# A change to a kernel

A Trainium2 kernel in raw Bass. Each change is traced through the code before it is run; then its result is given, and at the end why.

## The inputs

From the reference program:

~~~python
D_MODEL = 1024
BATCH = 1
SEQ = 256
DEPTH = 2
HEAD_DIM = 64
A_HEADS = 8
B_HEADS = 8
M_HEADS = 4
M_HEAD_DIM = 128
BRANCH_WIDTH = 512
N_BRANCH = 3
MOBA_BLOCK = 256
MOBA_TOPK = 3
IDX_HEADS = 8
IDX_DIM = 64
IDX_TOPK_MAX = 256
N_MEM = 256
ROPE_THETA = 500000.0
ROT_FRACTION = 4
Q_BLOCK = 128
RMS_EPS = 1e-6
IN_WIDTHS = (
    BRANCH_WIDTH, BRANCH_WIDTH, BRANCH_WIDTH, BRANCH_WIDTH,
    BRANCH_WIDTH, BRANCH_WIDTH, BRANCH_WIDTH, BRANCH_WIDTH,
    IDX_HEADS * IDX_DIM, IDX_DIM, IDX_HEADS,
    BRANCH_WIDTH, BRANCH_WIDTH,
    N_BRANCH * D_MODEL,
)
IN_COLS = sum(IN_WIDTHS)
GLA_HEADS = 4
GLA_WIDTH = GLA_HEADS * HEAD_DIM
GLA_GATE_RANK = 16
GLA_TAU = 16.0
GLA_CHUNK = 64
RWKV_HEADS = 4
RWKV_WIDTH = RWKV_HEADS * HEAD_DIM
RWKV_DECAY_RANK = 64
RWKV_ICLR_RANK = 64
RWKV_VRES_RANK = 32
RWKV_GATE_RANK = 160
RWKV_GN_EPS = 64e-5
NSA_HEADS = 8
NSA_KV_HEADS = 2
NSA_WIDTH = NSA_HEADS * HEAD_DIM
NSA_KV_WIDTH = NSA_KV_HEADS * HEAD_DIM
NSA_CMP_BLOCK = 32
def setup_inputs(seed=0):
    out = dict(first_inputs(seed))
    for name, value in second_inputs(seed + 1).items():
        if name != "x":
            out[name + "_2"] = value
    return out
def setup_inputs(seed=0):
    import zlib
    import numpy as np
    out = dict(_drawn_inputs(seed))
    spreads = {}
    factors = {'norm_g': 3.803,
     'mem_norm_g': 8.0,
     'final_g': 2.699,
     'gla_w_a2_2': 3.524,
     'gla_b_a_2': 8.0,
     'gla_ln_w_2': 7.358,
     'gla_ln_b_2': 8.0,
     'rwkv_mu_vres_2': 3.957,
     'rwkv_w2_2': 8.0,
     'rwkv_a0_2': 8.0,
     'rwkv_v0_2': 8.0,
     'rwkv_k_k_2': 40.163,
     'rwkv_k_a_2': 6.683,
     'rwkv_ln_w_2': 8.0,
     'rwkv_ln_b_2': 33.752,
     'nsa_pos_k_2': 64.0,
     'nsa_pos_v_2': 47.053}
    for name, (base, spread) in spreads.items():
        noise = np.random.default_rng([zlib.crc32(name.encode()), seed]).standard_normal(out[name].shape)
        drawn = base * np.exp(spread * noise) if base else spread * noise
        out[name] = jnp.asarray(drawn.astype(out[name].dtype))
    for name, factor in factors.items():
        out[name] = (out[name] * factor).astype(out[name].dtype)
    return out
~~~

## The kernel

This version passes the check below. Parts that the changes do not touch are left out, as marked.

~~~python
from contextlib import ExitStack
import numpy as np
import concourse.bass as bass
from concourse import mybir
P = 128
F32 = mybir.dt.float32
F32R = mybir.dt.float32r
ALU = mybir.AluOpType
ACT = mybir.ActivationFunctionType
AX_X = mybir.AxisListType.X
D = 1024
S = 256
NT = S // P
KC = D // P
DEPTH = 2
# ... lines 16 to 31 left out
SPLIT = 4
# ... lines 33 to 38 left out
    def at(self, k):
        return self.sem, self.base + k
# ... lines 41 to 55 left out
    def done(self, ins, signal=None):
        c = signal or self.chain
        ins.then_inc(c.sem, 1)
        c.n += 1
        self.open[c] = c.n
    def settle(self):
        for c, n in self.open.items():
            self.eng.wait_ge(c.sem, n)
        self.open = {}
class Weights:
    def __init__(self, ctx, nc, chip):
        self.nc, self.chip = nc, chip
        self.items, self.first, self.last = [], {}, {}
# ... lines 69 to 74 left out
    def add(self, layer, steps, sums, plain=()):
        for s, parts, last_use in steps:
            s = (layer, s)
            self.to[s] = sums(s[1])
            self.first[s] = len(self.items)
            for n, (src, nk, w) in enumerate(parts):
# ... lines 81 to 83 left out
                banks = self.to[s][0]
                self.items.append((src, nk, w, (banks, banks.index[layer, last_use]) if final else self.n_used))
# ... lines 86 to 89 left out
    def begin(self, s):
        return self.first[self.layer, s]
    def end(self, s):
        return self.last[self.layer, s]
    def wait_used(self, eng, i):
# ... lines 95 to 97 left out
        else:
            banks, use = last
            eng.wait_ge(banks.filled.sem, use + 1)
# ... lines 101 to 104 left out
    def part(self, i, lo):
        return self.chip.parts[:, self.kth[i] % SPLIT, lo]
# ... lines 107 to 117 left out
    def high(self, act, upto):
        while self.to_split < len(self.items) and self.to_split <= upto:
            i = self.to_split
            self.to_split += 1
            if i not in self.kth:
                continue
            k, (_, nk, w, _) = self.kth[i], self.items[i]
            if k >= SPLIT:
                self.wait_used(act, self.split_items[k - SPLIT])
            self.wait_landed(act, i)
            self.nc.scalar.copy(self.part(i, 0)[:, 0:nk, 0:w], self.raw(i)[:, 0:nk, 0:w]).then_inc(self.hi_ready.sem, 1)
# ... lines 129 to 134 left out
    def multiply(self, pe, s, n, hi, lo, tiles=range(NT), parts_in=None):
        banks, name, k0, opens, closes = self.to[self.layer, s]
# ... lines 137 to 147 left out
        for t in tiles:
            use = banks.at((name, t))
            b = banks.aps[use % len(banks.aps)]
            if n == 0 and opens:
                banks.fill_ahead(pe, (name, t), use - banks.filled.n)
# ... lines 153 to 160 left out
            if final:
                banks.full(ins)
# ... lines 163 to 174 left out
    def at(self, use, layer=None):
        return self.index[self.layer if layer is None else layer, use]
# ... lines 177 to 192 left out
    def wait_filled(self, eng, use, layer=None):
        eng.wait_ge(self.filled.sem, self.at(use, layer) + 1)
    def read(self, eng, use, layer=None):
        self.wait_filled(eng, use, layer)
        return self.aps[self.at(use, layer) % len(self.aps)]
    def taken(self, eng, use, layer=None):
        i, n = self.at(use, layer), len(self.aps)
        eng.wait_ge(self.emptied[i % n].sem, i // n + 1)
    def drained(self, eng, use, layer=None):
# ... lines 202 to 204 left out
    def empty(self, lane, ins, use, layer=None):
# ... lines 206 to 222 left out
class Places:
    def __init__(self, ctx, nc):
        self.ctx, self.nc, self.offset = ctx, nc, {}
    def __call__(self, name, shape):
        self.offset[name] = -(-self.nc.sbuf_base // 32) * 32
        return self.ctx.enter_context(self.nc.sbuf_tensor(name, shape, F32))
    def over(self, name, place, shape, skip=0):
        return self.nc.alloc_sbuf_tensor_at(name, shape, F32R, offset=self.offset[place] + 4 * skip)
class Chip:
    def __init__(self, ctx, nc):
        def sb(name, shape, dtype=F32):
            return ctx.enter_context(nc.sbuf_tensor(name, shape, dtype))
# ... lines 235 to 238 left out
        self.parts = sb("parts", [P, SPLIT, 2, 2, HALF], F32R)
# ... lines 240 to 242 left out
        self.ps = ctx.enter_context(nc.psum_tensor("ps", [P, 8, HALF], F32))
# ... lines 244 to 291 left out
def first_layers(ctx, nc, chip, A, W, PJ, TP, layers=DEPTH):
    with ExitStack() as place:
# ... lines 294 to 355 left out
        for l in range(layers):
# ... lines 357 to 360 left out
            if True:
# ... lines 362 to 527 left out
                def _(act):
                    lane = act_lane
                    if l == 0:
                        for i in range(4):
                            b = TP.read(act, ("mem", i))
                            lane.done(nc.scalar.copy(chip.memT[:, 2 * i:2 * i + 2, :], turned(b)), mem_cp)
                            W.high(act, min(i, 2))
                    else:
                        for n in range(1, 4):
                            W.high(act, W.begin(("mem", 0)) + n)
# ... lines 538 to 567 left out
                    def pace(s, n):
                        W.high(act, W.begin(s) + n + SPLIT - 1)
# ... lines 570 to 870 left out
STEPS2 = ([("in", j) for j in range(7)] + [("cmp", kv) for kv in range(2)]
          + [(k, j) for k in ("out_nsa", "out_mix") for j in range(2)]
          + [(k, j) for j in range(6) for k in ("gt", "up")] + [("dn", 0), ("dn", 1)])
def second_plan(A, W, PJ, NB_, CB, OB, DB, L, l):
    PJ.add(L, [(s, t) for s in STEPS2 if s[0] in ("gt", "up") or s[0] == "in" and s[1] not in (4, 5) for t in range(NT)])
    NB_.add(L, [(("in", j), t) for j in (4, 5) for t in range(NT)])
    CB.add(L, [("cmp", 1)])
# ... lines 878 to 894 left out
    OB.add(L, [(("out", j), t) for j in range(2) for t in range(NT)])
    DB.add(L, [(("dn", j), t) for j in range(2) for t in range(NT)])
    shared = {(k, j): (OB, ("out", j), k0, k0 > 0, k0 == 0) for k, k0 in (("out_nsa", 4), ("out_mix", 0)) for j in range(2)}
# ... lines 898 to 903 left out
    W.add(L, parts, lambda s: shared.get(s, (PJ, s, 0, True, True)), plain=[("cmp", 0), ("cmp", 1)])
def second_layers(ctx, nc, chip, A, out, W, PJ, TP, NB_, CB, XB, GB, ST, YB, BO, OB, DB, layers=DEPTH):
    with ExitStack() as place:
# ... lines 907 to 953 left out
        bn = sb("bn", [P, NT, 2, 6])
# ... lines 955 to 977 left out
        ev, before = {}, {}
        def E(name):
            if name not in ev:
                ev[name] = Count(ctx, nc, "e_" + name)
            return ev[name]
# ... lines 983 to 1001 left out
        for l in range(layers):
          L = DEPTH + l
          ctx.next_layer()
          for u in (PJ, TP, NB_, CB, XB, GB, ST, YB, BO, OB, DB, W):
              u.layer = L
          def ring_of(n):
              return XB if n < 3 else GB
          spare = [nc.alloc_sbuf_tensor_at(f"spare{l}_{n}", [P, 4 * HALF], F32,
                                           offset=chip.parts_at + 4 * 4 * HALF * ((W.kth[W.begin(("out_nsa", 0))] + n) % SPLIT))
                   for n in range(SPLIT)]
# ... lines 1012 to 1026 left out
          if True:
            block = Engines(nc)
            @block.sync
            def _(sp):
# ... lines 1031 to 1040 left out
                if l < layers - 1:
                    for t in range(NT):
                        for i in range(2):
                            OB.taken(sp, (("out", i), t))
# ... lines 1045 to 1054 left out
            def _(pe):
# ... lines 1056 to 1060 left out
                def product(s, hi, lo, apart=0, parts_in=lambda n: None, first=lambda n: None):
                    n_items = W.end(s) - W.begin(s) + 1
                    for n in range(n_items - apart):
                        first(n)
# ... lines 1065 to 1070 left out
                def turn_x(t, i):
# ... lines 1072 to 1074 left out
                    else:
                        DB.taken(pe, (("dn", i), t), L - 1)
# ... lines 1077 to 1257 left out
                def nsa(a):
                    if a < G2:
                        scores(a)
                    if 0 <= a - 1 < G2:
                        turn_p(a - 1)
                    if 0 <= a - 2 < G2:
                        values(a - 2)
# ... lines 1265 to 1321 left out
                def out_mix(j, n, t):
                    TP.taken(pe, ("y", t))
                    W.multiply(pe, ("out_mix", j), n, by_feature(OT), by_feature(x_lo), [t])
# ... lines 1325 to 1373 left out
                for j, extra in enumerate((in_step_1, in_step_2, in_step_3, in_step_4, in_step_5, in_step_6)):
                    product(("in", j + 1), by_feature(xT), by_feature(x_lo), first=extra)
                Rf = FT[:, F_R:F_R + 2, :]
                nsa(0)
# ... lines 1378 to 1403 left out
                nsa(1)
# ... lines 1405 to 1410 left out
                nsa(2)
# ... lines 1412 to 1418 left out
                head_sums("bn", "rkr")
                pe.wait_ge(*E("v_mixed").at(1))
                turn(("vt",), [FT[:, F_V + c, t * P:(t + 1) * P] for t in range(NT) for c in range(2)])
                nsa(3)
                turn_back(5)
                across(5)
                compressed()
                first_guess()
                inverse(5)
                compressed_kv()
                gla(2)
                nsa(4)
                for par in range(2):
                    XB.taken(pe, (("X", LEVELS - 1), par))
                b = TP.fill(pe, ("Q",))
                TP.drained(pe, ("W",))
                for u in range(8):
                    ins = pe.matmul(b[:, u * CH:(u + 1) * CH], TT[:, u, :], Wb[:, u, :], start=True, stop=True)
                TP.full(ins)
                for par in range(2):
                    b = XB.fill(pe, ("P", par))
                    for n in range(4):
                        c, t = n // 2, n % 2
                        ins = pe.matmul(b[:, n, :], BAt[:, t, 256 + c * P:256 + (c + 1) * P], TT[:, 4 * par + n, :],
                                        start=True, stop=True)
                    XB.full(ins)
                scores(5)
                for par in range(2):
                    if XB.at(("P", par)) % len(XB.aps) == 2:
                        XB.taken(pe, ("P", par))
                increment(0)
                turn_p(4)
                values(3)
                unknowns(1)
                increment(1)
                gla(3)
                from_state(1)
                unknowns(2)
                increment(2)
                block_scores()
                nsa(6)
                from_state(2)
                unknowns(3)
                gla(4)
                from_state(3)
                block_turn_p()
                nsa(7)
                gla(5)
                block_values(0)
                nsa(8)
                gla(6)
                block_values(1)
                nsa(9)
                for par in range(2):
                    GB.taken(pe, (("g", LEVELS), par))
                outputs(0)
                turn_n(0)
                nsa(10)
                nsa(11)
                outputs(1)
                nsa(12)
                out_nsa(0, [0])
                nsa(13)
                out_nsa(1, [0])
                turn_n(1)
                out_nsa(2, [0])
                out_nsa(0, [1])
                turn_y(0)
                out_nsa(1, [1])
                out_nsa(2, [1])
                out_nsa(3, [0, 1])
# ... lines 1490 to 1500 stand in the diff
                        turn(("x1", t, i), [x[:, t, (4 * i + c) * P:(4 * i + c + 1) * P] for c in range(4)])
                    for n in range(KC // 2):
                        W.multiply(pe, ("gt", 0), n, by_feature(xT), by_feature(x1_lo), [t], parts_in=(
                            lambda: pe.wait_ge(*E("x1_high").at(2 * t + n // 2 + 1)), lambda: TP.taken(pe, ("x1", t, n // 2))))
                def turn_acts(j):
                    c0, w = FCOLS[j]
                    PJ.drained(pe, (("up", j), 1))
                    for i in range(c0 // 256, (c0 + w) // 256):
                        turn(("a", i), [H[:, t, (2 * i + c) * P:(2 * i + c + 1) * P] for c in range(2) for t in range(NT)])
                for j in range(6):
                    if j >= 1:
                        product(("gt", j), by_feature(xT), by_feature(x1_lo))
                        turn_acts(j - 1)
                    product(("up", j), by_feature(xT), by_feature(x1_lo))
                turn_acts(5)
                turned_before = FC // 2 - 2
                TP.taken(pe, ("a", turned_before - 1))
                for j in range(2):
                    product(("dn", j), by_feature(aT), lambda k, t: H_lo[:, t, k * P:(k + 1) * P], apart=3 * j,
                            parts_in=lambda n: None if j or n < turned_before else (
                                lambda: pe.wait_ge(*E("a_high").at(n + 1)), lambda: TP.taken(pe, ("a", n))))
            @block.scalar
            def _(act):
                lane = act_lane
                sc = nc.scalar
                def x_high(t):
                    for i in range(2):
                        b = TP.read(act, ("x", t, i))
                        lane.done(sc.copy(xT[:, 4 * i:4 * i + 4, t * P:(t + 1) * P], b.rearrange("p (c n) -> p c n", c=4)), E("x_high"))
                i0 = W.begin(("in", 0))
                for n in range(1, 2 if l == 0 else 4):
                    W.high(act, i0 + n)
                x_high(0)
                if l == 0:
                    W.high(act, i0 + 3)
                else:
                    before["root"]()
                x_high(1)
                W.high(act, i0 + 3)
                if l == 0:
                    PJ.drained(act, (("out", 1), NT - 1), L - 1)
                    for t in range(NT):
                        lane.done(sc.activation(junk, x[:, t, :], ACT.Square, accum_out=fst[:, 0, t:t + 1]), E("fin_sq"))
                        lane.settle()
                    act.wait_ge(*E("fin_sc").at(1))
                    lane.done(sc.activation(fst[:, 2, :], fst[:, 1, :], ACT.Sqrt), E("fin_rt"))
                    act.wait_ge(*E("fin_rs").at(1))
                    for t in range(NT):
                        lane.done(sc.activation(x[:, t, :], chip.xg[:, t, :], ACT.Copy, scale=fst[:, 0, t:t + 1]), E("x_normed"))
                def casts(s, n):
                    W.high(act, W.begin(s) + n + SPLIT - 1)
                def pace(s, read=lambda: None):
                    for n in range(W.end(s) - W.begin(s) + 1):
                        casts(s, n)
                    read()
                def taken_in(out, b, t):
                    if l == 0:
                        return sc.activation(out, b, ACT.Copy, scale=fst[:, 0, t:t + 1])
                    return sc.copy(out, b)
                def take_in(j):
                    c0, w = COLS2[j]
                    for t in range(NT):
                        b = PJ.read(act, (("in", j), t))
                        if j == 6:
                            lane.done(taken_in(DD[1][:, t].rearrange("p (g a d) -> p g a d", g=2, a=2),
                                               b[:, 0:P].rearrange("p (g d) -> p g d", g=2).unsqueeze(2).to_broadcast([P, 2, 2, HD]), t))
                            PJ.empty(lane, taken_in(H[:, t, NVS:IN2], b[:, P:w], t), (("in", j), t))
                            continue
                        PJ.empty(lane, taken_in(H[:, t, c0:c0 + w], b[:, 0:w], t), (("in", j), t))
# ... lines 1570 to 1674 left out
                def nsa(a):
                    if 0 <= a - 1 < G2:
                        turned_p(a - 1)
                    if a < G2:
                        exps(a)
# ... lines 1680 to 1705 left out
                exps(1)
                kept(("kp", 0), KPt[:, 0])
                kept(("kp", 1), KPt[:, 1])
                decayed(2)
                turned_p(1)
                turned_back(4)
                across(4)
                exps(2)
                kept(("ba", 0), BAt[:, 0])
                kept(("ba", 1), BAt[:, 1])
                b = TP.read(act, ("vt",))
                TP.empty(lane, sc.copy(VT, both(b)), ("vt",))
                turned_p(2)
                turned_back(5)
                across(5)
                exps(3)
                kept(("W",), Wb.rearrange("p u d -> p (u d)"))
                decayed(3)
                turned_p(3)
                kept(("Q",), Qb.rearrange("p u d -> p (u d)"))
                for par in range(2):
                    r = slice(64 * par, 64 * par + 64)
                    b = XB.read(act, ("P", par))
                    XB.empty(lane, sc.copy(PTf[r, :, :].rearrange("p c s -> p (c s)"), b[r, :, :].rearrange("p u n -> p (u n)")), ("P", par))
                exps(4)
                for k, n in enumerate(("ln1_w_2", "ln1_b_2", "ln2_w_2", "ln2_b_2")):
                    act.dma_start(ln[:, k, :], A[n][l].partition_broadcast(P)).then_inc(E("ln_in").sem, 16)
                nsa(5)
                def state_decay(i):
                    ST.taken(act, ("D", i - 1))
                    for c in (2, 3, 0, 1):
                        lane.done(sc.activation(SP[(i + 1) % 2][:, c, :], SP[i % 2][:, c, :], ACT.Copy,
                                                scale=EP[:, c, i * CH + CH - 1:i * CH + CH]), E("decayed") if c == 1 else None)
                def between(i):
                    r = slice(64 * (i % 2), 64 * (i % 2) + 64)
                    b = TP.read(act, ("I", i))
                    TP.empty(lane, sc.copy(Y[r, i // 2, :], b[r, :]), ("I", i))
                state_decay(1)
                decayed(4)
                between(1)
                state_decay(2)
                nsa(6)
                act.wait_ge(*E("mxc").at(1))
                lane.done(sc.activation(spare[2][:, 0:256], spare[2][:, 0:256], ACT.Exp), E("pc_exp"))
                between(2)
                decayed(5)
                between(3)
                act.wait_ge(*E("bpt_full").at(1))
                lane.done(sc.copy(spare[2][:, 256:512], ptb[:, 0:S]), E("bpt"))
                def squares(t):
                    act.wait_ge(*E("centred").at(t + 1))
                    lane.done(sc.activation(CUM[:, 2 * t:2 * t + 2, :].rearrange("p m n -> p (m n)"), YB.read(act, ("Y", t)),
                                            ACT.Square), E("squared"))
                def n_high(t):
                    b = TP.read(act, ("n", t))
                    lane.done(sc.copy(OT[:, 4:8, t * P:(t + 1) * P], b.rearrange("p (c n) -> p c n", c=4)), E("n_high"))
                def deviation(t):
                    act.wait_ge(*E("var").at(t + 1))
                    eight = slice(8 * t, 8 * t + 8)
                    lane.done(sc.activation(st[:, 2, eight], st[:, 1, eight], ACT.Sqrt), E("sd"))
                first = W.begin(("out_nsa", 0))
                nsa(7)
                W.high(act, first)
                nsa(8)
                W.high(act, first + 1)
                nsa(9)
                BO.wait_filled(act, ("block", 1))
                W.high(act, first + 2)
                n_high(0)
# ... lines 1775 to 1782 stand in the diff
                    b = TP.read(act, ("y", t))
# ... lines 1784 to 1797 stand in the diff
                        act.wait_ge(E("lnv").sem, n + t + 1)
                        lane.done(sc.activation(mv[:, t, 1:2], mv[:, t, 1:2], ACT.Sqrt), E("lns"))
                    def x1_high(t):
                        for i in range(2):
                            b = TP.read(act, ("x1", t, i))
# ... lines 1803 to 1813 stand in the diff
                        before["root"] = lambda root=root: root(1)
                    if k == 0:
                        x1_high(1)
                        def turned_acts(j):
                            c0, w = FCOLS[j]
                            for i in range(c0 // 256, (c0 + w) // 256):
                                b = TP.read(act, ("a", i))
                                lane.done(sc.copy(aT[:, 2 * i:2 * i + 2, :], turned(b)), E("a_high"))
                        def sigmoids(j, tiles=range(NT)):
                            for t in tiles:
                                b = PJ.read(act, (("gt", j), t))
                                if j >= 1:
                                    PJ.drained(act, (("up", j - 1), t))
                                w = FCOLS[j][1]
                                lane.done(sc.activation(sg[:, t, 0:w], b[:, 0:w], ACT.Sigmoid), E("sig"))
                            if j >= 1:
                                turned_acts(j - 1)
                        sigmoids(0, [0])
                        for j in range(6):
                            pace(("gt", j), lambda: sigmoids(j, [1] if j == 0 else range(NT)))
                            pace(("up", j))
                        turned_acts(5)
                        pace(("dn", 0))
                        for i in range(W.begin(("dn", 1)), W.end(("dn", 1)) - 1):
                            W.high(act, i + SPLIT - 1)
            @block.vector
            def _(dve):
                lane = dve_lane
                v = nc.vector
                def tt(out, a, b, op, e=None, settle=True):
                    if settle:
                        lane.settle()
                    lane.done(v.tensor_tensor(out, a, b, op), e)
                def ts(out, a, s1, s2, o1, o2=None, e=None, settle=True):
                    if settle:
                        lane.settle()
                    ins = v.tensor_scalar(out, a, s1, s2, o1, o2) if o2 is not None else v.tensor_scalar(out, a, s1, None, o1)
                    lane.done(ins, e)
                def stt(out, a, s, b, o0, o1, e=None, settle=True):
                    if settle:
                        lane.settle()
                    lane.done(v.scalar_tensor_tensor(out=out, in0=a, scalar=s, in1=b, op0=o0, op1=o1), e)
                def low(dst, use, hi, i, e):
                    b = TP.read(dve, use)
                    dve.wait_ge(*E(e).at(i + 1))
                    TP.empty(lane, v.tensor_tensor(dst, turned(b), hi, ALU.subtract), use)
                def x_low(t):
                    for i in range(2):
                        b = TP.read(dve, ("x", t, i))
                        dve.wait_ge(*E("x_high").at(2 * t + i + 1))
                        n = (slice(None), slice(4 * i, 4 * i + 4), slice(t * P, (t + 1) * P))
                        TP.empty(lane, v.tensor_tensor(x_lo[n], b.rearrange("p (c n) -> p c n", c=4), xT[n], ALU.subtract), ("x", t, i))
                x_low(0)
                if l:
                    before["finish"]()
                x_low(1)
                if l == 0:
                    dve.wait_ge(*E("fin_sq").at(NT))
                    lane.done(v.tensor_scalar(fst[:, 1, :], fst[:, 0, :], 1.0 / D, RMS_EPS, ALU.mult, ALU.add), E("fin_sc"))
                    dve.wait_ge(*E("fin_rt").at(1))
                    lane.done(v.reciprocal(fst[:, 0, :], fst[:, 2, :]), E("fin_rs"))
                def roped(j, t, c0, n, col, e):
                    b = NB_.read(dve, (("in", j), t))
                    if j == 4:
                        dve.wait_ge(*E("gg_in").at(t + 1))
                    def by_head(u):
                        return u.rearrange("p (h d) -> p h d", d=HD)
                    nh = n // HD
                    X, a_, b_ = by_head(b[:, c0:c0 + n]), by_head(ra[:, t, 0:n]), by_head(rb[:, t, 0:n])
# ... lines 1883 to 2007 left out
                def nsa(a):
                    if a < G2:
                        soft(a)
                    outcome(a)
# ... lines 2012 to 2106 left out
                def bonus():
                    b = TP.read(dve, ("bn",))
                    lane.settle()
                    TP.empty(lane, v.tensor_tensor(BON[:, :, :], both(b), Vn, ALU.mult), ("bn",))
# ... lines 2111 to 2114 left out
                nsa(0)
                blocks(1, "vc")
                masked("AK", AK, M_STRICT)
                dve.wait_ge(*E("eye").at(1))
                joined(0)
                decays(0)
                for c in range(2):
                    stt(TM2[:, c, :], FT[:, F_R + c, :], vec[:, V_RK + c:V_RK + c + 1], FT[:, F_K + c, :], ALU.mult, ALU.mult,
                        E("rkr"), settle=False)
                tt(Rn, Rn, EP[:, 2:4, :], ALU.mult, E("r_tilde"))
                joined(1)
                dve.wait_ge(*E("exps").at(5))
                tt(KP[:, 0:2, :], FT[:, F_GK:F_GK + 2, :], EE[:, 0:2, :], ALU.mult)
                tt(GQt[:, :, :], FT[:, F_GQ:F_GQ + 2, :], EP[:, 0:2, :], ALU.mult, settle=False)
                tt(BB[:, :, :], BB[:, :, :], EE[:, 2:4, :], ALU.mult, settle=False)
                tt(Kn, Kn, EE[:, 2:4, :], ALU.mult, E("kp"))
                lane.done(v.memset(HIDk, 0.0))
                lane.done(v.memset(HIDv.rearrange("p f b m -> p (f b m)"), 0.0))
                lane.done(v.memset(kblk, 0.0))
                gelu_in()
                masked("RB", RB, M_INCL)
                joined(2)
                gla(0)
                nsa(1)
                lane.done(v.memset(SP[1][:, :, :], 0.0))
                lane.done(v.memset(Y[0:64, 0, :], 0.0))
                gelu_out()
                joined(3)
                gla(1)
                nsa(2)
                values_mixed()
                joined(4)
                masked("RK", RK, M_INCL)
                bonus()
                nsa(3)
                compressed()
                joined(5)
                compressed_kv()
                gla(2)
                nsa(4)
                def norm(t):
                    yv = YB.read(dve, ("Y", t)).rearrange("p (h d) -> p h d", d=HD)
                    sv = CUM[:, 2 * t:2 * t + 2, :].rearrange("p m (h d) -> p (m h) d", d=HD)
                    mean, var, sd = (st[:, n, 8 * t:8 * t + 8] for n in (0, 1, 2))
                    return yv, sv, mean, var, sd
                def centre(t):
                    b = YB.read(dve, ("Y", t))
                    TP.taken(dve, ("I", 2 * t + 1))
                    tt(b[:, :], b[:, :], Y[:, t, :], ALU.add)
                    yv, _, mean, _, _ = norm(t)
                    lane.settle()
                    lane.done(v.tensor_reduce(mean, yv, AX_X, ALU.add))
                    ts(mean, mean, 1.0 / HD, None, ALU.mult)
                    tt(yv, yv, mean.unsqueeze(2).to_broadcast([P, 8, HD]), ALU.subtract, E("centred"))
                def spread(t):
                    yv, sv, inv, var, sd = norm(t)
                    dve.wait_ge(*E("squared").at(t + 1))
                    lane.done(v.tensor_reduce(var, sv, AX_X, ALU.add))
                    for m, eps in ((0, LN_EPS), (1, RWKV_GN_EPS)):
                        ts(var[:, 4 * m:4 * m + 4], var[:, 4 * m:4 * m + 4], 1.0 / HD, eps, ALU.mult, ALU.add,
                           E("var") if m else None, settle=m == 0)
                def scale(t):
                    yv, sv, inv, var, sd = norm(t)
                    dve.wait_ge(*E("sd").at(t + 1))
                    lane.settle()
                    lane.done(v.reciprocal(inv, sd))
                    lane.settle()
                    YB.empty(lane, v.tensor_tensor(Y[:, t, :].rearrange("p (h d) -> p h d", d=HD), yv,
                                                   inv.unsqueeze(2).to_broadcast([P, 8, HD]), ALU.mult), ("Y", t))
# ... lines 2184 to 2191 stand in the diff
                    lane.done(v.tensor_copy(OT[:, 0:4, n], b))
                    lane.settle()
                    TP.empty(lane, v.tensor_tensor(x_lo[:, 0:4, n], b, OT[:, 0:4, n], ALU.subtract), ("y", t))
                def n_low(t):
                    b = TP.read(dve, ("n", t))
                    dve.wait_ge(*E("n_high").at(t + 1))
                    n = (slice(None), slice(4, 8), slice(t * P, (t + 1) * P))
                    TP.empty(lane, v.tensor_tensor(x_lo[n], b.rearrange("p (c n) -> p c n", c=4), OT[n], ALU.subtract), ("n", t))
                def step(i):
                    t, r = i // 2, slice(64 * (i % 2), 64 * (i % 2) + 64)
                    TP.taken(dve, ("Q",))
                    q_ = Qb.rearrange("p (a c t) d -> p c a t d", a=2, c=2)[r, :, :, t, :]
                    us = Us[r, t, :].rearrange("p (c a d) -> p c a d", c=2, a=2)
                    if i == 0:
                        lane.settle()
                        lane.done(v.tensor_copy(us, q_), E("u0"))
                    else:
                        b = TP.read(dve, ("U", i))
                        lane.settle()
                        TP.empty(lane, v.tensor_tensor(us, b[r, 0:256].rearrange("p (c a d) -> p c a d", c=2, a=2), q_, ALU.add), ("U", i))
                def grown(i):
                    b = ST.read(dve, ("D", i)).rearrange("p (c n) -> p c n", c=4)
                    new = SP[(i + 1) % 2]
                    if i:
                        dve.wait_ge(*E("decayed").at(i))
                    lane.settle()
                    for hf in range(2):
                        h = slice(64 * hf, 64 * hf + 64)
                        ins = (v.tensor_tensor(new[h, :, h], new[h, :, h], b[h, :, h], ALU.add) if i else
                               v.tensor_copy(new[h, :, h], b[h, :, h]))
                        ST.empty(lane, ins, ("D", i)) if hf else lane.done(ins)
                step(0)
                grown(0)
                soft(5)
                step(1)
                outcome(5)
                grown(1)
                gla_scale(3)
                step(2)
                gla_join(3)
                grown(2)
                block_soft()
                soft(6)
                gla_scale(4)
                step(3)
                outcome(6)
                gla_join(4)
                dve.wait_ge(*E("gg_sig").at(1))
                tt(FT[:, F_GG:F_GG + 2, :], FT[:, F_GG:F_GG + 2, :], TM, ALU.mult)
                block_sums()
                nsa(7)
                gla(5)
                block_output(0)
                nsa(8)
                gla(6)
                nsa(9)
                block_output(1)
                nsa(10)
                n_low(0)
                nsa(11)
                centre(0)
                nsa(12)
                spread(0)
                nsa(13)
                n_low(1)
                scale(0)
                centre(1)
                mixed(0)
# ... lines 2260 to 2272 stand in the diff
                    lane.done(v.bn_aggr(mv[:, t, :], bn[:, t, :, :].rearrange("p a b -> p (a b)")))
                    ts(mv[:, t, 1:2], mv[:, t, 1:2], LN_EPS, None, ALU.add, e=E("lnv"))
                    dve.wait_ge(E("ln_in").sem, 64 * (l + 1))
                    for j in range(2):
                        b = banks.read(dve, ((s, j), t), L)
                        stt(b, b, mv[:, t, 0:1], ln[:, 2 * k, j * HALF:(j + 1) * HALF], ALU.subtract, ALU.mult, settle=False)
                    dve.wait_ge(E("lns").sem, 2 * NT * l + NT * k + t + 1)
                    lane.done(v.reciprocal(mv[:, t, 1:2], mv[:, t, 1:2]))
                    lane.settle()
                    for j in range(2):
                        b, half_ = banks.read(dve, ((s, j), t), L), slice(j * HALF, (j + 1) * HALF)
                        banks.empty(lane, v.scalar_tensor_tensor(out=x[:, t, half_], in0=b, scalar=mv[:, t, 1:2], in1=ln[:, 2 * k + 1, half_],
                                                              op0=ALU.mult, op1=ALU.add), ((s, j), t), L)
                def x1_low_part(t):
                    for i in range(2):
                        b = TP.read(dve, ("x1", t, i))
                        dve.wait_ge(*E("x1_high").at(2 * t + i + 1))
                        n = (slice(None), slice(4 * i, 4 * i + 4), slice(t * P, (t + 1) * P))
                        TP.empty(lane, v.tensor_tensor(x1_lo[n], b.rearrange("p (c n) -> p c n", c=4), xT[n], ALU.subtract), ("x1", t, i))
                if l == 0:
                    dve.wait_ge(*E("x_normed").at(NT))
                residual(OB, "out", 0, 0)
# ... lines 2295 to 2302 stand in the diff
                    c0, w = FCOLS[j]
                    for i in range(c0 // 256, (c0 + w) // 256):
                        b = TP.read(dve, ("a", i))
                        dve.wait_ge(*E("a_high").at(i + 1))
                        TP.empty(lane, v.tensor_tensor(
                            H_lo[:, :, 2 * i * P:(2 * i + 2) * P].rearrange("p t (c n) -> p c t n", c=2),
                            turned(b).rearrange("p c (t n) -> p c t n", t=NT),
                            aT[:, 2 * i:2 * i + 2, :].rearrange("p c (t n) -> p c t n", t=NT), ALU.subtract), ("a", i))
                for j in range(6):
                    c0, w = FCOLS[j]
                    for t in range(NT):
                        b = PJ.read(dve, (("gt", j), t))
                        dve.wait_ge(*E("sig").at(2 * j + t + 1))
                        PJ.empty(lane, v.tensor_tensor(sg[:, t, 0:w], b[:, 0:w], sg[:, t, 0:w], ALU.mult), (("gt", j), t))
                    if j >= 1:
                        low_acts(j - 1)
                    lane.settle()
                    for t in range(NT):
                        b = PJ.read(dve, (("up", j), t))
                        lane.settle()
                        ins = v.tensor_tensor(H[:, t, c0:c0 + w], b[:, 0:w], sg[:, t, 0:w], ALU.mult)
                        PJ.empty(lane, ins, (("up", j), t))
                low_acts(5)
                for j, t in ((0, 0), (0, 1), (1, 0)):
                    residual(DB, "dn", j, t)
                layer_norm(1, 0)
                def finish(residual=residual, layer_norm=layer_norm):
                    residual(DB, "dn", 1, 1)
                    layer_norm(1, 1)
                if l == layers - 1:
                    finish()
                else:
                    before["finish"] = finish
def layout(inputs):
    a = {k: np.ascontiguousarray(v) for k, v in inputs.items()}
    def by_feature(v):
        return np.ascontiguousarray(v.reshape(DEPTH, -1, P).transpose(0, 2, 1))
    a["vec1"] = np.concatenate([by_feature(a["norm_g"]), by_feature(a["mem_norm_g"])], axis=2)
    a["ident"] = np.eye(P, dtype=np.float32)
    tok = np.arange(S).reshape(NT, P).T
    a["cbias"] = np.where(np.arange(S)[None, None, :] <= tok[:, :, None], 0.0, NEG).astype(np.float32)
    def rope(theta, half):
        inv = np.float32(theta) ** (-np.arange(half, dtype=np.float32) / np.float32(half))
        ang = tok[:, :, None].astype(np.float32) * inv[None, None, :]
        c, s = np.cos(ang), np.sin(ang)
        return np.stack([np.concatenate([c, c], -1), np.concatenate([-s, s], -1)], axis=2).astype(np.float32)
    a["rope1"] = rope(500000.0, 8)
    a["rope2"] = rope(10000.0, 32)
    def at(v, size, off):
        out = np.zeros((DEPTH, size), np.float32)
        out[:, off:off + v.shape[1]] = v
        return out
    def late(v):
        return np.concatenate([np.zeros_like(v[:1]), v], axis=0)
    mu = a["rwkv_mu_2"]
    cols = [mu[:, 0:1024], at(mu[:, 1024:], P, P - 32), at(late(a["rwkv_mu_vres_2"]), P, P - 32), a["rwkv_w0_2"], a["rwkv_a0_2"],
            late(a["rwkv_v0_2"]), a["rwkv_k_k_2"], a["rwkv_k_a_2"], a["rwkv_r_k_2"].reshape(DEPTH, -1), a["gla_b_a_2"],
            a["gla_ln_w_2"], a["rwkv_ln_w_2"], a["gla_ln_b_2"], a["rwkv_ln_b_2"]]
    a["vec2"] = np.concatenate([by_feature(v) for v in cols], axis=2)
    def rows(v, off):
        out = np.zeros((DEPTH, P, S), np.float32)
        out[:, off:off + v.shape[1]] = v
        return out
    g2 = a["rwkv_g2_2"]
    a["smallw"] = np.ascontiguousarray(np.stack([
        rows(a["gla_w_a2_2"], P - 16), rows(late(a["rwkv_v2_2"]), P - 32), rows(a["rwkv_w2_2"], 0), rows(a["rwkv_a2_2"], 64),
        g2[:, 0:P], rows(g2[:, P:], P - 32)], axis=2))
    a["pos"] = np.ascontiguousarray(np.stack([a["nsa_pos_k_2"], a["nsa_pos_v_2"]], axis=1)
# ... lines 2371 to 2374 left out
    gla, nsa = w[:, :, :1040], np.split(w[:, :, 2096:], [512, 640, 768, 896, 1024, 1152, 1280], axis=2)
    q = nsa[0].reshape(DEPTH, D, 2, 4, HD).transpose(0, 1, 3, 2, 4).reshape(DEPTH, D, 512)
    a["w_in_2"] = np.concatenate([w[:, :, 1040:2096], late(a["w_in_vres_2"]), gla[:, :, 1024:], gla[:, :, :1024],
                                  nsa[1], nsa[3], nsa[5], q, nsa[2], nsa[4], nsa[6], nsa[7]], axis=2)
# ... lines 2379 to 2395 left out
def build(nc, A, out, first=DEPTH, second=DEPTH):
    with Scope() as ctx:
        chip = Chip(ctx, nc)
        W = Weights(ctx, nc, chip)
# ... lines 2400 to 2408 left out
        OB = Banks(ctx, nc, "ob", [chip.bank(i) for i in (1, 4, 0, 5)])
        DB = Banks(ctx, nc, "db", [chip.bank(4 + i) for i in range(4)])
        for l in range(first):
            first_plan(A, W, PJ, TP, l)
        for l in range(second):
            second_plan(A, W, PJ, NB_, CB, OB, DB, first + l, l)
        W.low(nc.gpsimd)
        chip.consts_in = Count(ctx, nc, "consts2_in")
        with ExitStack() as c1:
# ... lines 2418 to 2428 left out
            first_layers(ctx, nc, chip, A, W, PJ, TP, first)
        ctx.enter_context(nc.sbuf_tensor("consts", [P, KC * S + NT * 2 * 16], F32))
# ... lines 2431 to 2433 left out
        second_layers(ctx, nc, chip, A, out, W, PJ, TP, NB_, CB, XB, GB, ST, YB, BO, OB, DB, second)
# ... lines 2435 to 2444 left out
~~~

## The check

Each version is built for the chip and then run in the instruction-level simulator with its race detector on. The run must end, and the outputs must be finite and agree with the reference within bounds. A version can fail by a data race, a semaphore race, a deadlock, NaN or inf, wrong values, a read of memory that it has not written, or a refusal by the build. The simulator fills memory that was never written with NaN and refuses most reads of bytes that still belong to an earlier tile.

## Change 1, to the kernel above

~~~diff
--- before.py
+++ after.py
@@ -1490,11 +1490,8 @@
                 out_mix(0, 0, 0)
                 turn_y(1)
                 out_mix(0, 1, 0)
-                for n in range(2):
-                    out_mix(0, n, 1)
-                for t in range(NT):
-                    for n in range(2):
-                        out_mix(1, n, t)
+                for j, n, t in ((1, 0, 0), (0, 0, 1), (0, 1, 1), (1, 1, 0), (1, 0, 1), (1, 1, 1)):
+                    out_mix(j, n, t)
                 for t in range(NT):
                     for i in range(2):
                         OB.taken(pe, (("out", i), t))
@@ -1775,8 +1772,8 @@
                 nsa(10)
                 W.high(act, first + 3)
                 nsa(11)
+                nsa(12)
                 squares(0)
-                nsa(12)
                 deviation(0)
                 n_high(1)
                 def weighted(t):
@@ -1784,14 +1781,13 @@
                     for c in range(4):
                         ins = sc.activation(b[:, c * P:(c + 1) * P], b[:, c * P:(c + 1) * P], ACT.Identity,
                                             scale=vec[:, V_LNW + c:V_LNW + c + 1], bias=vec[:, V_LNB + c:V_LNB + c + 1])
-                        lane.done(ins, E("weighted") if c == 3 else None)
+                        lane.done(ins, E("weighted") if c % 2 else None)
                 weighted(0)
                 squares(1)
-                W.high(act, first + SPLIT)
+                W.high(act, first + SPLIT + 2)
                 deviation(1)
-                W.high(act, first + SPLIT + 1)
+                W.high(act, first + SPLIT + 3)
                 weighted(1)
-                W.high(act, first + SPLIT + 3)
                 for k in range(2):
                     first_gate = W.begin(("gt", 0))
                     def root(t, n=2 * NT * l + NT * k):
@@ -1803,11 +1799,12 @@
                             lane.done(sc.copy(xT[:, 4 * i:4 * i + 4, t * P:(t + 1) * P], b.rearrange("p (c n) -> p c n", c=4)),
                                       E("x1_high"))
                     if k == 0:
-                        W.high(act, first_gate + 1)
+                        W.high(act, first_gate + 2)
                     root(0)
                     if k == 0:
+                        W.high(act, first_gate + 3)
+                    if k == 0:
                         x1_high(0)
-                        W.high(act, first_gate + 3)
                     if k == 0 or l == layers - 1:
                         root(1)
                     else:
@@ -2184,8 +2181,9 @@
                 def mixed(t):
                     n = slice(t * P, (t + 1) * P)
                     b = TP.read(dve, ("y", t)).rearrange("p (c n) -> p c n", c=4)
-                    dve.wait_ge(*E("weighted").at(t + 1))
+                    dve.wait_ge(*E("weighted").at(2 * t + 1))
                     tt(b[:, 0:2], b[:, 0:2], FT[:, F_GG:F_GG + 2, n], ALU.mult)
+                    dve.wait_ge(*E("weighted").at(2 * t + 2))
                     tt(b[:, 2:4], b[:, 2:4], BON[:, :, n], ALU.add, settle=False)
                     tt(b[:, 2:4], b[:, 2:4], GT[:, :, n], ALU.mult)
                     lane.settle()
@@ -2260,13 +2258,17 @@
                 spread(1)
                 scale(1)
                 mixed(1)
-                def residual(banks, s, j, t, L=L):
+                def joined_x(banks, s, j, t, L=L):
                     b = banks.read(dve, ((s, j), t), L)
                     lane.settle()
                     lane.done(v.scalar_tensor_tensor(out=b, in0=x[:, t, j * HALF:(j + 1) * HALF], scalar=ALPHA, in1=b,
                                                      op0=ALU.mult, op1=ALU.add))
-                    lane.settle()
-                    lane.done(v.bn_stats(bn[:, t, j, :], b))
+                def moments(banks, s, j, t, L=L):
+                    lane.settle()
+                    lane.done(v.bn_stats(bn[:, t, j, :], banks.read(dve, ((s, j), t), L)))
+                def residual(banks, s, j, t, joined_x=joined_x, moments=moments):
+                    joined_x(banks, s, j, t)
+                    moments(banks, s, j, t)
                 def layer_norm(k, t, l=l, L=L):
                     banks, s = ((OB, "out"), (DB, "dn"))[k]
                     lane.settle()
@@ -2295,8 +2297,9 @@
                 residual(OB, "out", 0, 1)
                 residual(OB, "out", 1, 0)
                 layer_norm(0, 0)
+                joined_x(OB, "out", 1, 1)
                 x1_low_part(0)
-                residual(OB, "out", 1, 1)
+                moments(OB, "out", 1, 1)
                 layer_norm(0, 1)
                 x1_low_part(1)
                 def low_acts(j):
~~~

### Trace

1. The diff, in order.
   - PE: `out_mix` order after `(0,1,0)` becomes (1,0,0), (0,0,1), (0,1,1), (1,1,0), (1,0,1), (1,1,1). This touches OB banks, `parts` slots and the used and filled counts.
   - Scalar: `nsa(12)` moves before `squares(0)`.
   - Scalar: `weighted` signals at c = 1 and c = 3 instead of c = 3 only.
   - Scalar: `W.high` targets become first+6 before `deviation(1)` and first+7 before `weighted(1)`, then first_gate+2 before `root(0)` and first_gate+3 before `x1_high(0)`.
   - Vector: `mixed` waits for `weighted` at 2t+1, multiplies columns 0:2, then waits at 2t+2.
   - Vector: `residual` is split into `joined_x` and `moments`. The pair for (1,1) now straddles `x1_low_part(0)`.

2. PE order and OB counts. Does the new order fill OB out of its planned order? `OB.add` lists out0 t0, out0 t1, out1 t0, out1 t1. `shared` gives `out_mix` k0 = 0, opens False, closes True, so `banks.full` comes on n = 1 only. The n = 1 calls run as (0,1,0), (0,1,1), (1,1,0), (1,1,1), which gives fills 1, 2, 3, 4 in plan order. The opening was done by `out_nsa`, with 4 banks for 4 uses. Both parts of (j,t) still run n = 0 before n = 1: (1,0,0) before (1,1,0), and (1,0,1) before (1,1,1).

3. Used counts. A non-final item carries `self.n_used`, in add order. Item (out_mix,0,n=0) ends with (0,0,1), and (out_mix,1,n=0) ends with (1,0,1), so the former still retires first. The exact increment line in `multiply` is left out, but any increment on the last tile keeps its order.

4. Could the split schedule deadlock? Taking `out_nsa` as items first..first+3 and `out_mix` as first+4..first+7, PE now needs first+6 for (1,0,0), before (0,0,1).
   - `W.high(first+6)` splits first+4, +5 and +6. They reuse the slots of first+0, +1 and +2, whose last reads are `out_nsa(0,[1])`, `out_nsa(1,[1])` and `out_nsa(2,[1])`. Those need `n_high(1)` and `n_low(1)`, both earlier than `deviation(1)`.
   - `W.high(first+7)` needs `out_nsa(3,[0,1])`, which precedes `out_mix(0,0,0)` and needs nothing from `weighted(1)`.
   - `weighted(1)` needs `turn_y(1)`, which stands after `out_mix(0,0,0)`. That product needs first+4 split and `mixed(0)`, and the latter needs `weighted(0)`, issued earlier.
   No cycle appears in the printed order.

5. Gate splits. first_gate+2 is first+10 and waits for the end of (1,0,1). first_gate+3 is first+11 and waits for the filled count of out1 t1. PE reaches (1,1,1) with first+7 split and `mixed(1)` done, and neither waits for `root(0)` or `x1_high(0)`. The raw-ring lines are left out. Nothing printed makes PE wait for `root(0)` or `x1_high(0)` before (1,1,1).

6. `nsa(12)` before `squares(0)`. Assuming G2 is 12 (its definition is left out), `nsa(12)` on the scalar engine is `turned_p(11)`. It waits for PE `turn_p(11)`, which needs `soft(11)` from Vector `nsa(11)`, before `centre(0)`. Could PE be stuck at `outputs(1)` for a YB bank that only `scale(0)` empties? `scale(0)` needs `deviation(0)`, which stood after `nsa(12)` before the change too, so that edge is unchanged. `outcome(13)` itself needs the last turned probabilities and so cannot be their source.

7. The `joined_x` and `moments` split. `joined_x(OB,"out",1,1)` writes its bank and increments the lane. `moments` calls `lane.settle()` before `bn_stats`, so the write is complete when it is read. `x1_low_part(0)` touches other banks and `x1_lo`. The wait for out1 t1 before `x1_low_part(0)` is met by PE `out_mix(1,1,1)`, which precedes the x1 transposes. The calls in the dn phase go through `residual`, whose default arguments capture both helpers of this layer, including their `L`. This closes for `finish` in the next layer as well.

8. `weighted` counts. `E("weighted")` now gets 2 increments per tile and 4 per layer. Waits are 1 and 2 for t = 0, 3 and 4 for t = 1, over the layer's base. `done` advances `c.n` with each increment. Value 1 means c = 1 is complete. The Trainium skill's PSUM page calls the ScalarE queue strict FIFO, and c = 0 stands before it. Numerically, columns 0:2 are ready.

9. What is the scalar engine doing at that moment? The loop is `for c in range(4): ins = sc.activation(b[:, c * P:(c + 1) * P], b[:, c * P:(c + 1) * P], ACT.Identity, ...)`. Its operand is `TP.read(act, ("y", t))`, one 512-column fp32 use, so 2 KiB per partition. The use is filled by PE transposes, which write only PSUM, so b is one PSUM bank. After c = 1 increments, c = 2 and c = 3 still read and write columns 256:512 of that bank on 128 partitions.

10. The Vector side for t = 0: `dve.wait_ge(*E("weighted").at(1))`, then `tt(b[:, 0:2], b[:, 0:2], FT[...], ALU.mult)`. The second wait, `at(2)`, stands after this instruction. `tt` only adds `lane.settle()`, which concerns Vector's own counters. Hence nothing orders the Vector read and write of columns 0:256 against ACTIVATEs c = 2 and c = 3. For t = 1 the waits are 3 and 4, with the same gap.

11. Do disjoint columns save it? The Trainium skill's PSUM page says that two engines on one bank and 32-partition quadrant collide even at disjoint columns, and that guarding must be by bank, not address. All four quadrants are shared here. Before the change the single wait came after c = 3, so both engines never held the bank together. Vector is normally already parked at this wait, after `centre(1)`, so the overlap is likely in time as well as unordered.

12. Weighing. The reordered products, the weight splits and the late `bn_stats` close on the printed lines. The half-bank handoff in `mixed` leaves ACTIVATE c = 2, 3 and a Vector multiply on one PSUM bank with no order between them, in both tiles and both layers. The forecast is a PSUM bank conflict reported as a data race. The remaining doubt is whether the detector judges by bank rather than by address.

Verdict before the run: it fails with a data race (chance of passing: 24 in 100).

### Result

The version failed with a data race.

~~~text
PsumBankConflict: PSUM bank conflict (core 0): DVE READ(ps) and the earlier Activation WRITE(ps) both use PSUM bank 3, partitions 0-31, and nothing orders them: the earlier instruction is Activation instruction #637 and engine DVE is only synchronized with Activation instructions through #635.
Prior Instruction I-10168 : ACT Activation out=[dt.float32@ps_set+1920:[[4096, 128], [1, 128]]] in=[dt.float32@ps_set+1920:[[4096, 128], [1, 128]], dt.float32@vec2s_set+31:[[32, 128], [1, 1]], dt.float32@vec2s_set+27:[[32, 128], [1, 1]], 0] func=ActivationFunctionType.Identity  update:S[e_weighted]++1
Current Instruction I-11091 : DVE TensorTensor wait:S[e_centred]>=2 out=[dt.float32@ps_set+1536:[[4096, 128], [1, 256]]] in=[dt.float32@ps_set+1536:[[4096, 128], [1, 256]], dt.float32@FT_set+3840:[[4352, 128], [256, 2], [1, 128]]] op=AluOpType.mult  update:S[dve2]++1
~~~

## Trying a fix

Steps 9 to 11 found this fault. Activation #637, at `ps_set+1920`, is `weighted(0)` with c = 3; the DVE multiply at `ps_set+1536` is ordered only through #635, the c = 1 signal. Both use bank 3. The repair must make `mixed` wait for c = 3 first.

~~~diff
--- before.py
+++ after.py
@@ -2182,7 +2182,6 @@
                     n = slice(t * P, (t + 1) * P)
                     b = TP.read(dve, ("y", t)).rearrange("p (c n) -> p c n", c=4)
-                    dve.wait_ge(*E("weighted").at(2 * t + 1))
+                    dve.wait_ge(*E("weighted").at(2 * t + 2))
                     tt(b[:, 0:2], b[:, 0:2], FT[:, F_GG:F_GG + 2, n], ALU.mult)
-                    dve.wait_ge(*E("weighted").at(2 * t + 2))
                     tt(b[:, 2:4], b[:, 2:4], BON[:, :, n], ALU.add, settle=False)
                     tt(b[:, 2:4], b[:, 2:4], GT[:, :, n], ALU.mult)
~~~

The wait counts 2 and 4 match the c = 3 signals of tiles 0 and 1, so all four ACTIVATEs finish before Vector touches the bank. Two increments per tile still occur, and the scalar engine waits for nothing new, so no cycle arises. The remaining risk is a second fault hidden by the first, in the left-out ring or counting lines behind the reordered products, weight splits or late moments; the printed order closes for each. Chance of passing: 88 in 100.

The patched version passed the check.

The run confirms that one wait for the second count of each tile orders the bank; the patched version was not run on a chip. The patch cures the fault and gives up the overlap of the first multiply with c = 2 and 3; the c = 1 signal now releases nothing by itself. "The repair must make `mixed` wait" is too strong: a scalar wait for that multiply before c = 2 would also order them. The reorderings passed together, none tested alone.

## Why change 1 failed

The rule comes from the Trainium skill's PSUM page and from the message: accesses of two engines to one bank and quadrant must be ordered, disjoint columns or not. By that page a real overlap raises `PSUM_COLLISION`, with wrong reads or dropped writes, so a chip run is exposed to harm (not run). Before the change, `weighted` was signalled at `c == 3` alone, and `mixed` waited for it ahead of its first multiply.

The trace in hindsight. The forecast was right. Steps 9 to 11 decided it, and the points named there hold: one bank, c = 2 and c = 3 still open, and guarding by bank. The result settles step 12's doubt: the detector judges by bank and partitions. It names tile 0 only; tile 1 and the second layer follow from the same lines but were not reported. Step 3, step 4's item numbering, step 5's raw-ring remark and step 6's G2 and `outcome(13)` rested on left-out lines or guesses; the patched version keeps those reorderings and runs to the end in the simulator. Step 11's "Vector is normally already parked" is an unmeasured guess.

To carry over. When a completion signal is moved earlier so that a second engine can start on part of a PSUM tile, check whether the first engine's remaining instructions use the same bank and quadrants; disjoint columns do not separate them.
